# Decoder layer: forgetting attention, state-space mixer, convolutional gated FFN, per-layer embedding

A Trainium2 kernel in raw Bass, and a series of changes to it. Each change is traced through the code, then its result is given.

Weights stream from HBM through a ring of four slots: the sync engine loads a chunk into `w_raw`, the scalar engine makes `w_hi`, the vector engine makes the remainder `w_lo`, and the tensor engine multiplies into the eight PSUM banks. The counters `w_landed`, `w_hi_made`, `w_lo_made` and `w_used` order these four engines per chunk. Tables built by `plan` place the attention, state-space and normalisation steps between chunks, a fixed `LEAD` behind the tensor engine. GpSimd builds the masks and, for each of four norms, the sum of squares of the residual `xT`. The FFN runs in `Fori` loops whose unit steps (convolution, SiLU, product, hi and lo parts) are pinned to chunk indices by `UNIT_AT`, and the last FFN group is finished inside the first chunks of the down projection.

## The inputs

The reference program's inputs, by name, type and shape:

~~~text
x: float32 [1, 256, 2048]
p: float32 [1, 1, 256, 256]
mix_norm_w: float32 [1, 2048]
w_in: float32 [1, 2048, 5664]
fox_forget_bias: float32 [1, 16]
ssd_conv_w: float32 [1, 4, 1536]
ssd_conv_b: float32 [1, 1536]
ssd_dt_bias: float32 [1, 16]
ssd_A_log: float32 [1, 16]
ssd_D: float32 [1, 16]
ssd_norm_w: float32 [1, 1024]
w_out: float32 [1, 2048, 2048]
ffn_norm_w: float32 [1, 2048]
w_gate_up: float32 [1, 2048, 11264]
ffn_conv_w: float32 [1, 3, 5632]
ffn_conv_b: float32 [1, 5632]
w_down: float32 [1, 5632, 2048]
ple_norm_w: float32 [1, 2048]
w_ple_gate: float32 [1, 2048, 2048]
w_ple_proj: float32 [1, 256, 2048]
final_norm_w: float32 [2048]
~~~

## The kernel

This version passes the check below. Parts that the changes do not touch are left out, as marked.

~~~python
from contextlib import ExitStack
import concourse.bass as bass
from concourse import mybir
F32 = mybir.dt.float32
F32R = mybir.dt.float32r
BF16 = mybir.dt.bfloat16
ALU = mybir.AluOpType
ACT = mybir.ActivationFunctionType
AX_X = mybir.AxisListType.X
P = 128
EPS = 1e-6
MASKED = -1e30
RING = 4
CHUNK = 1024
COLS = 512
MT = COLS // P
CONV_STEPS = 9
GATE_STEPS = 7
SOFTPLUS_STEPS = 16
def build(nc, x, p, mix_norm_w, w_in, fox_forget_bias, ssd_conv_w, ssd_conv_b, ssd_dt_bias, ssd_A_log,
          ssd_D, ssd_norm_w, w_out, ffn_norm_w, w_gate_up, ffn_conv_w, ffn_conv_b, w_down, ple_norm_w,
          w_ple_gate, w_ple_proj, final_norm_w, out):
    _, T, D = x.shape
    TT = T // P
    KD = D // P
    DP = p.shape[3]
    H = fox_forget_bias.shape[1]
    W = ssd_norm_w.shape[1]
    HD = W // H
    WT = W // P
    CW = ssd_conv_w.shape[2]
    GN = (CW - W) // 2
    G = GN // P
    CT = CW // P
    F = ffn_conv_w.shape[2]
    FT = F // P
    KC = ssd_conv_w.shape[1]
    KF = ffn_conv_w.shape[1]
# ... lines 39 to 48 left out
        def __init__(self, name, view, col, operand, banks, chunks, by_token=False):
            self.name, self.view, self.col, self.operand = name, view, col, operand
            self.banks, self.chunks, self.by_token = banks, chunks, by_token
    SET_A, SET_B, SET_C, SET_D = (2, 3), (4, 5), (0, 1), (6, 7)
    KP = KD // 2
# ... lines 54 to 60 left out
    NG = F // COLS
    n_ffn = len(front)
    n_down = n_ffn + NG * KD
    KDN = FT // 2
    NDN = D // COLS
# ... lines 66 to 72 left out
    assert n_ffn % RING == 0 and n_down % RING == 0 and n_ple % RING == 0 and NG % 2 == 1 and KDN % RING == 2
    def last_of(steps, base):
        return {g.name: base + i for i, (g, c) in enumerate(steps)}
    done = last_of(front, 0) | last_of(tail, n_ple)
    ctx = ExitStack()
    with ctx:
        def sb(name, shape, dt=F32):
            return ctx.enter_context(nc.sbuf_tensor(name, shape, dt))
        def sem(name):
            return ctx.enter_context(nc.semaphore(name))
# ... lines 83 to 98 left out
        def at(name, shape, dt=F32, offset=None):
            size = 4 if dt != BF16 else 2
            for n in shape[1:]:
                size *= n
            offset = top[0] if offset is None else offset
            top[0] = max(top[0], (offset + size + 31) // 32 * 32)
            assert arena + top[0] <= nc.sbuf_usable_end, (name, arena + top[0], nc.sbuf_usable_end)
            return nc.alloc_sbuf_tensor_at(name, shape, dt, offset=arena + offset)
# ... lines 107 to 151 left out
        ps = ctx.enter_context(nc.psum_tensor("ps", [P, 8, 512], F32))
        MIXW, FFNW, PLEW, FINW = (slice(i * KD, (i + 1) * KD) for i in range(4))
# ... lines 154 to 192 left out
        def load_chunk(sp, n, src, q=0):
            if n >= RING:
                sp.wait_ge(w_lo_made, n + RING * q - RING + 1)
            sp.dma_start(w_raw[:, n % RING, :].rearrange("p (a c) -> p a c", a=2), src).then_inc(w_landed[n % RING], 16)
        def make_hi(act, n, q=0):
            act.wait_ge(w_landed[n % RING], 16 * (n // RING + q + 1))
            if n >= RING:
                act.wait_ge(w_used, n + RING * q - RING + 1)
            act.activation(w_hi[:, n % RING, :], w_raw[:, n % RING, :], ACT.Copy).then_inc(w_hi_made, 1)
        def make_lo(dve, n, q=0):
            dve.wait_ge(w_hi_made, n + RING * q + 1)
            dve.tensor_tensor(w_lo[:, n % RING, :], w_raw[:, n % RING, :], w_hi[:, n % RING, :],
                              ALU.subtract).then_inc(w_lo_made, 1)
        def chunk_of(g, c):
            return g.view[:, 2 * c:2 * c + 2, g.col:g.col + COLS]
# ... lines 208 to 217 left out
        def pair_tiles(first, last):
            return [(kk, m, first and kk == 0, last and kk == 1) for kk in range(2) for m in range(MT)]
        down_banks = (SET_B, SET_D, SET_C, SET_A)
        def ple_banks(i):
            return ((SET_B, SET_D), (SET_C, SET_A))[i % 2]
# ... lines 223 to 240 left out
        evacuated |= {f"k{i}": (dve_evac, 2 + i + 1) for i in range(2)}
        evacuated |= {n: (act_evac, i + 1) for i, n in enumerate(("v0", "v1", "z0", "z1"))}
        evacuated |= {n: (conv_step, CONV_STEPS * (2 * i + 1) + 1) for i, n in enumerate(("bc", "x0", "x1"))}
        NORM = KD // 2
        evacuated |= {f"o{i}": (x_new, NORM + 2 * i + 2) for i in range(NDN)}
        evacuated |= {f"dn{i}": (x_new, 2 * NORM + 2 * i + 2) for i in range(NDN)}
        bank_user = {}
        def wait_banks(pe, name, banks):
            waits = {}
            for b in banks:
                if b in bank_user:
                    s, val = bank_user[b]
                    waits[s.name] = (s, max(val, waits.get(s.name, (s, 0))[1]))
                bank_user[b] = evacuated[name]
            for s, val in waits.values():
                pe.wait_ge(s, val)
        LEAD = 3
        end = {g.name: done[g.name] for g in in_groups + out_groups}
        pe_after, act_after, dve_after = {}, {}, {}
        def after(table, n, what, *args):
            table.setdefault(n, []).append((what, args))
        def plan():
            def all_after(n, name, *args):
                after(pe_after, n, name, *args)
                after(act_after, n + LEAD, name, *args)
                after(dve_after, n + LEAD, name, *args)
            all_after(end["q0"], "stats0")
            for g in in_groups[:-1]:
                after(act_after, end[g.name] + LEAD, "leave", g)
                after(dve_after, end[g.name] + LEAD, "leave", g)
            all_after(end["q1"], "fd")
            all_after(end["k0"], "cums")
            all_after(end["bc"] + 3, "cb", 0)
            all_after(end["bc"] + 5, "cb", 1)
            all_after(end["x1"] + 3, "turn_xs")
            a0 = end["v1"] + 2
            span = end["x1"] + 1 - a0
            for i in range(H + 2):
                all_after(a0 + i * span // (H + 1), "fox", i)
            all_after(end["x1"] + 2, "turn_fox")
            b0 = end["x1"] + 4
            for i in range(H + 1):
                all_after(b0 + i * 15 // 16, "ssd", i)
            last = len(in_groups) * KP - 1
            assert b0 + H * 15 // 16 >= last
            after(act_after, end["z1"] + LEAD, "leave", in_groups[-1])
            after(dve_after, end["z1"] + LEAD, "leave", in_groups[-1])
            all_after(b0 + H * 15 // 16 + 1, "gate")
            for g in ("o0", "o1", "o2"):
                i = int(g[1])
                after(act_after, end[g] + LEAD, "leave_out", i)
                after(dve_after, end[g] + LEAD, "leave_out", i)
        plan()
        STATS1_AT = 11
        UNIT_AT = (3, 6)
        STATS2_AT = 7
        group_end = [(KP + 1) * (i + 1) - 1 for i in range(NDN - 1)]
        ple_leave_at = {n + LEAD: i for i, n in enumerate(group_end)}
        ple_scale_at = {n + LEAD + 1: i for i, n in enumerate(group_end)}
        turn_out_at = {n + LEAD + 1: i for i, n in enumerate(group_end)}
        copy_out_at = {n + LEAD + 3: i for i, n in enumerate(group_end)}
        def run(table, n, steps):
            for name, args in table.get(n, ()):
                if name in steps:
                    steps[name](*args)
        def flush(table, n, steps):
            for m in sorted(k for k in table if k >= n):
                run(table, m, steps)
        S_BANKS = (0, 1)
        TURN_BANK, SPARE_BANK = 6, 7
        @block.sync
        def _(sp):
            def param_rows(dst_tile, at_row, src, n):
                sp.dma_start(par_rows[at_row:at_row + n, dst_tile, :], src.rearrange("(r p) -> r p", p=P)).then_inc(par_landed, 16)
            row = 0
            for src, n in ((mix_norm_w[0], KD), (ffn_norm_w[0], KD), (ple_norm_w[0], KD), (final_norm_w, KD),
                           (ssd_norm_w[0], WT), (ssd_conv_b[0], CT), (ffn_conv_b[0], FT)):
                param_rows(0, row, src, n)
                row += n
            for i in range(KC):
                param_rows(1, i * CT, ssd_conv_w[0, i], CT)
            param_rows(1, KC * CT, ffn_conv_w[0, 0], FT)
            param_rows(2, 0, ffn_conv_w[0, 1], FT)
            param_rows(2, FT, ffn_conv_w[0, 2], FT)
            for t in range(TT):
                sp.dma_start(xtok[:, t, :], x[0, t * P:(t + 1) * P, :]).then_inc(x_landed, 16)
            for n in range(2):
                load_chunk(sp, n, chunk_of(*front[n]))
            sp.dma_start(ptok[:, :, :], p[0, 0].rearrange("(t p) c -> p t c", p=P)).then_inc(p_landed, 16)
            with nc.allow_non_contiguous_dma(reason="the forget and dt columns of w_in are 16 wide"):
                sp.dma_start(w_fd[:, :, 0:H], win_v[:, :, c_f:c_f + H]).then_inc(fd_landed, 16)
                sp.dma_start(w_fd[:, :, H:2 * H], win_v[:, :, c_dt:c_dt + H]).then_inc(fd_landed, 16)
                column = lambda a: a[0].rearrange("(h a) -> h a", a=1)
                sp.dma_start(fdc[0:H, 0:1], column(fox_forget_bias)).then_inc(small_landed, 16)
                sp.dma_start(fdc[H:2 * H, 0:1], column(ssd_dt_bias)).then_inc(small_landed, 16)
                sp.wait_ge(consts_made, 1)
                sp.dma_start(fdc[H:2 * H, 2:3], column(ssd_A_log)).then_inc(alog_landed, 16)
            sp.dma_start(d_all[:, :], ssd_D[0:1, :].to_broadcast([P, H])).then_inc(small_landed, 16)
            for n in range(2, len(front)):
                load_chunk(sp, n, chunk_of(*front[n]))
            gu = wgu_v.rearrange("p k (a n) -> p k a n", a=2)
            for k in range(KD):
                load_chunk(sp, n_ffn + k, gu[:, k, :, 0:COLS])
            with sp.Fori(0, NG // 2) as i:
                for j in range(2):
                    for k in range(KD):
                        load_chunk(sp, n_ffn + (1 + j) * KD + k,
                                   gu[:, k, :, bass.ds(i * (2 * COLS) + (1 + j) * COLS, COLS)], i * (2 * KD // RING))
            for g in range(NDN):
                n0 = n_down + g * KDN
                cols = slice(g * COLS, (g + 1) * COLS)
                for c in range(2):
                    load_chunk(sp, n0 + c, wdn_v[:, 2 * c:2 * c + 2, cols])
                with sp.Fori(0, KDN // RING) as q:
                    for j in range(RING):
                        load_chunk(sp, n0 + 2 + j, wdn_v[:, bass.ds(q * (2 * RING) + 2 * (2 + j), 2), cols], q)
            for i, (g, c) in enumerate(tail):
                load_chunk(sp, n_ple + i, chunk_of(g, c))
            out_v = out[0].rearrange("(t p) n -> p t n", p=P)
            for i in range(TT * NDN):
                t, j = i // NDN, i % NDN
                sp.wait_ge(out_final, i + 1)
                sp.dma_start(out_v[:, t, j * COLS:(j + 1) * COLS], out_tok[:, t, j * COLS:(j + 1) * COLS]).then_inc(stored, 16)
            sp.wait_ge(stored, 16 * TT * NDN)
        @block.gpsimd
        def _(pool):
            steps = [0]
            def link(ins):
                steps[0] += 1
                ins.then_inc(pool_step, 1)
            def linked():
                pool.wait_ge(pool_step, steps[0])
            def select(dst, src, keep, fill, base, per_partition, per_column, n):
                return pool.affine_select(out=dst, in_=src, compare_op=keep, fill=fill, base=base,
                                          pattern=[[per_column, n]], channel_multiplier=per_partition)
            pool.memset(fdc[:, 2:3], 0.0).then_inc(consts_made, 1)
            link(pool.memset(ident[:, :], 0.0))
            link(pool.memset(sel_f[:, :], 0.0))
            link(pool.memset(fdc[:, 1:2], -1.0))
            link(pool.memset(fdw[:, 0, :], 1.0))
            link(pool.memset(mask_q[:, :], 0.0))
            link(pool.memset(mask_s[:, :], 0.0))
            pool.memset(eps[:, :], EPS).then_inc(consts_made, 1)
            linked()
            select(ident[:, :], ident[:, :], ALU.not_equal, 1.0, 0, 1, -1, P).then_inc(consts_made, 1)
            pool.memset(ones[:, :], 1.0).then_inc(consts_made, 1)
            link(select(sel_f[:, :], sel_f[:, :], ALU.not_equal, 1.0, 0, 1, -1, 2 * H))
            linked()
            select(sel_f[:, :], sel_f[:, :], ALU.not_equal, 1.0, -2 * H, 1, -1, 2 * H).then_inc(masks_made, 1)
            select(fdc[:, 1:2], fdc[:, 1:2], ALU.is_ge, 1.0, H - 1, -1, 0, 1).then_inc(masks_made, 1)
            select(fdw[:, 0, P:P + 1], fdw[:, 0, P:P + 1], ALU.is_ge, 0.0, H - 1, -1, 0, 1).then_inc(masks_made, 1)
            select(mask_q[:, :], mask_q[:, :], ALU.is_ge, MASKED, 0, 1, -1, P).then_inc(masks_made, 1)
            select(mask_s[:, :], mask_s[:, :], ALU.is_ge, MASKED, 0, -1, 1, P).then_inc(masks_made, 1)
            pool.wait_ge(masks_made, 5)
            for i, half in enumerate((kE[P // 2:P, :, :], kO[0:P // 2, :, :], conv_in[:, :, 0:4])):
                pool.memset(half, 0.0).then_inc(masks_made, 1)
                pool.wait_ge(masks_made, 6 + i)
            for norm in range(4):
                if norm == 1:
                    pool.wait_ge(a_exp, 1)
                    select(fdc[:, 3:4], fdc[:, 3:4], ALU.is_ge, 1.0, -H, 1, 0, 1).then_inc(a_ready, 1)
                for b in range(KD // 2):
                    pool.wait_ge(x_new, norm * (KD // 2) + b + 1)
                    if b == 0 and norm > 0:
                        pool.wait_ge(sums_made, norm)
                    pair = xT[:, 2 * b:2 * b + 2, :]
                    if b == 0:
                        link(pool.tensor_tensor(sumsq[:, :, :], pair, pair, ALU.mult))
                        continue
                    linked()
                    link(pool.tensor_tensor(sq[:, :, :], pair, pair, ALU.mult))
                    linked()
                    ins = pool.tensor_tensor(sumsq[:, :, :], sumsq[:, :, :], sq[:, :, :], ALU.add)
                    if b == KD // 2 - 1:
                        ins.then_inc(squares_made, 1)
                    else:
                        link(ins)
        @block.tensor
        def _(pe):
            pe.wait_ge(consts_made, 4)
            pe.wait_ge(par_landed, 16 * 14)
            for i, r in enumerate(par_spans):
                mm = pe.transpose(ps[:, 0, i * P:i * P + r], par_rows[0:r, i, :], ident[0:r, 0:r])
            mm.then_inc(par_turned, 1)
            for b in range(KD // 2):
                bank = (b + 2) % 8
                if b == 0:
                    pe.wait_ge(x_landed, 16 * TT)
                if bank == 0:
                    pe.wait_ge(par_copied, 1)
                for kk in range(2):
                    for t in range(TT):
                        k = 2 * b + kk
                        mm = pe.transpose(ps[:, bank, kk * T + t * P:kk * T + t * P + P],
                                          xtok[:, t, k * P:(k + 1) * P], ident[:, :])
                mm.then_inc(x_turned, 1)
            def turn_p():
                pe.wait_ge(p_landed, 16)
                pe.wait_ge(x_new, 7)
                for kk in range(2):
                    for t in range(TT):
                        mm = pe.transpose(ps[:, 0, kk * T + t * P:kk * T + t * P + P],
                                          ptok[:, t, kk * P:(kk + 1) * P], ident[:, :])
                mm.then_inc(p_turned, 1)
            def stats(norm, bank, columns=True, rows_=True):
                pe.wait_ge(squares_made, norm + 1)
                if rows_:
                    for j in range(2):
# ... lines 449 to 456 left out
            def stats0():
                turn_p()
                pe.wait_ge(x_new, KD // 2)
                stats(0, SPARE_BANK)
            def fd():
                pe.wait_ge(wfd_scaled, 1)
                for k in range(KD):
                    mm = pe.matmul(ps[0:2 * H, TURN_BANK, 0:T], w_fd[:, k, :], xT[:, k, :],
                                   start=k == 0, stop=k == KD - 1)
                mm.then_inc(fd_ready, 1)
            def cums():
                pe.wait_ge(fd_step, SOFTPLUS_STEPS)
                pe.wait_ge(root_made, 1)
                for t in range(TT):
                    mm = pe.transpose(ps[:, SPARE_BANK, t * 2 * H:(t + 1) * 2 * H],
                                      fdw[:, 6, t * P:(t + 1) * P], ident[0:2 * H, 0:2 * H])
                mm.then_inc(dt_turned, 1)
            def cb(g):
                if g == 0:
                    pe.wait_ge(silu_made, 2)
                    pe.wait_ge(dt_copied, 1)
                else:
                    pe.wait_ge(cb_copied, g)
                for s, l0, width, dst in ((0, 0, T, 0), (1, P, P, T)):
# ... lines 481 to 554 left out
            def turn_xs():
                pe.wait_ge(silu_made, 6)
                pe.wait_ge(y_made, H)
                pe.wait_ge(mix_lo_made, WT // 2)
                for i, (t, half) in enumerate((t, half) for t in range(TT) for half in range(2)):
                    for j in range(4):
                        mm = pe.transpose(ps[:, (0, 1, 6, 7)[i], j * P:(j + 1) * P],
                                          xsT[:, 4 * half + j, t * P:(t + 1) * P], ident[:, :])
                    mm.then_inc(xs_turned, 1)
# ... lines 564 to 573 left out
            def turn_fox():
                pe.wait_ge(y_made, H)
                turn_y(y_fox, 0, 0)
            def gate():
                pe.wait_ge(y_normed, TT)
                turn_y(z, 0, WT // 2)
            steps = dict(stats0=stats0, fd=fd, cums=cums, cb=cb, fox=fox, ssd=ssd, turn_xs=turn_xs,
                         turn_fox=turn_fox, gate=gate)
            for n, (g, c) in enumerate(front):
                if n == 0:
                    pe.wait_ge(x_new, 4)
                if c == 0:
# ... lines 586 to 588 left out
                    if g.name == "o3":
                        pe.wait_ge(mix_lo_made, WT)
                if g.name == "q0":
                    pe.wait_ge(h_lo_made, 2 * c + 2)
# ... lines 593 to 597 left out
            def ffn_chunk(n, k, half, q=0):
                return multiply(pe, n, lambda _: hHi[:, k, :], lambda _: hLo[:, k, :],
                                [(k, m, k == 0, k == KD - 1) for m in range(2 * MT)],
                                [4 * half + b for b in range(4)], q)
# ... lines 602 to 618 left out
            for g in range(NDN):
                n0 = n_down + g * KDN
                def chunk(j, q, first=False, last=False):
                    at_ = (lambda t, k: t[:, 2 * j + k, :]) if isinstance(q, int) else \
                        (lambda t, k: t[:, bass.ds(q * (2 * RING) + (2 * j + k), 1), :])
                    return multiply(pe, n0 + j, lambda k: at_(actHi, k), lambda k: at_(actLo, k),
                                    pair_tiles(first, last), down_banks[g], q)
                pe.wait_ge(ffn_lo, 2 * (NG - 1) if g == 0 else 2 * NG)
                for j in range(2):
                    chunk(j, 0, first=j == 0)
# ... lines 629 to 635 left out
            def turn_out(i):
                gate_banks, _ = ple_banks(i)
                pe.wait_ge(ple_scaled, MT * (i + 1))
                pe.wait_ge(ple_step, 4 * (i + 1))
                for t in range(TT):
                    for m in range(MT):
                        mm = pe.transpose(ps[:, gate_banks[t], m * P:(m + 1) * P],
                                          finT[:, MT * i + m, t * P:(t + 1) * P], ident[:, :])
                    mm.then_inc(out_turned, 1)
# ... lines 645 to 665 left out
        def _(act):
            def copy(dst, src, scale=1.0):
                return act.activation(dst, src, ACT.Copy, scale=scale)
            def make_h(norm, k, gain):
                act.wait_ge(x_new, norm * NORM + k // 2 + 1)
                copy(hHi[:, k, :], xT[:, k, :], gain[:, k:k + 1]).then_inc(h_hi_made, 1)
            def stats(norm, bank, a=0, b=T):
                act.wait_ge(sums_made, norm + 1)
                act.activation(root[:, a:b], ps[:, bank, a:b], ACT.Sqrt, bias=eps[:, :], scale=1.0 / D).then_inc(root_made, 1)
            def leave(g):
# ... lines 676 to 685 left out
                for t in range(TT):
                    dst = (v if g.name[0] == "v" else z)[:, t, half * COLS:(half + 1) * COLS]
                    ins = act.activation(dst, ps[:, g.banks[t], :], ACT.Copy if g.name[0] == "v" else ACT.Silu,
                                         scale=rms_col[:, t:t + 1])
                ins.then_inc(act_evac, 1)
            def p_hi():
                act.wait_ge(p_turned, 1)
                copy(pHi[:, :, :], ps[:, 0, :]).then_inc(p_hi_made, 1)
            def stats0():
                p_hi()
                stats(0, SPARE_BANK, 0, T + TT)
            def fd():
                act.wait_ge(fd_step, 2)
                act.activation(fdw[:, 2, :], fdw[:, 1, :], ACT.Abs).then_inc(fd_abs, 1)
                act.wait_ge(fd_abs, 1)
                act.activation(fdw[:, 3, :], fdw[:, 2, :], ACT.Exp, scale=-1.0).then_inc(fd_exp, 1)
                act.wait_ge(alog_landed, 16)
                act.activation(fdc[:, 3:4], fdc[:, 2:3], ACT.Exp).then_inc(a_exp, 1)
            def fox(i):
                if i >= 1 and i <= H:
# ... lines 706 to 710 left out
                if i < H:
                    h = i
                    act.wait_ge(max_made, 2 * h + 2)
                    if h >= 2:
                        act.wait_ge(prob_turned, h - 1)
                    for t, (a, b) in enumerate(((0, P), (P, 3 * P))):
                        act.activation(prob[:, h % 2, a:b], ps[:, S_BANKS[h % 2], a:b], ACT.Exp,
                                       bias=neg_max[:, h, t:t + 1], accum_out=row_sum[:, h, t:t + 1]).then_inc(prob_made, 1)
            def ssd(i):
                if i < H:
                    h = i
                    act.wait_ge(e_ready, h + 1)
                    if h >= 2:
                        act.wait_ge(m_made, h - 1)
                    act.activation(decay[:, h % 2, :], ps[:, S_BANKS[h % 2], 0:3 * P], ACT.Exp).then_inc(decay_made, 1)
            def turn_fox():
                for b in range(WT // 2):
                    act.wait_ge(y_turned, b + 1)
                    copy(mixHi[:, 2 * b:2 * b + 2, :], ps[:, 6 + b % 2, :]).then_inc(mix_hi_made, 1)
            def gate():
# ... lines 731 to 734 left out
                act.activation(y_root[:, :], ssq[:, :], ACT.Sqrt, bias=eps[:, :], scale=1.0 / W).then_inc(y_root_made, 1)
                for b in range(WT // 2):
                    act.wait_ge(y_turned, WT // 2 + b + 1)
                    for kk in range(2):
                        k = 2 * b + kk
                        copy(mixHi[:, WT + k, :], ps[:, 6 + b % 2, kk * T:(kk + 1) * T],
                             par_ssdn[:, k:k + 1]).then_inc(mix_hi_made, 1)
            def leave_out(i):
                for k in range(MT * i, MT * (i + 1)):
                    make_h(1, k, par_ffn)
            steps = dict(leave=leave, stats0=stats0, fd=fd, fox=fox, ssd=ssd, turn_fox=turn_fox, gate=gate,
                         leave_out=leave_out)
            act.wait_ge(par_copied, 1)
            act.wait_ge(consts_made, 4)
            for n in range(len(front)):
# ... lines 750 to 755 left out
                make_hi(act, n_ffn + k)
                run(act_after, n_ffn + k, steps)
                if k == LEAD:
                    leave_out(NDN - 1)
                if k == STATS1_AT + LEAD:
                    stats(1, 4)
            def ffn_unit_silu(u):
                act.wait_ge(ffn_step, u * GATE_STEPS + GATE_STEPS)
                act.activation(silu_g[:, :, :], gate_out[:, :, :], ACT.Silu).then_inc(ffn_silu, 1)
            def ffn_unit_hi(u):
                act.wait_ge(ffn_act, u + 1)
                dst = actHi[:, 2 * u:2 * u + 2, :] if isinstance(u, int) else actHi[:, bass.ds(u * 2, 2), :]
                copy(dst, gate_out[:, :, :]).then_inc(ffn_hi, 1)
            with act.Fori(0, NG // 2) as i:
                for j in range(2):
                    for k in range(KD):
                        make_hi(act, n_ffn + (1 + j) * KD + k, i * (2 * KD // RING))
                        for b in range(2):
                            if k == UNIT_AT[b]:
                                ffn_unit_silu(i * 4 + (2 * j + b))
                            if k == UNIT_AT[b] + 1:
                                ffn_unit_hi(i * 4 + (2 * j + b))
            for g in range(NDN):
                n0 = n_down + g * KDN
                peeled = 10 if g == 0 else 6
                for c in range(peeled):
                    make_hi(act, n0 + c)
                    if g == 0:
                        for b in range(2):
                            if c == UNIT_AT[b]:
                                ffn_unit_silu(2 * (NG - 1) + b)
                            if c == UNIT_AT[b] + 1:
                                ffn_unit_hi(2 * (NG - 1) + b)
                    elif c == LEAD:
                        for k in range(MT * (g - 1), MT * g):
                            make_h(2, k, par_ple)
                with act.Fori(0, (KDN - peeled) // RING) as q:
                    for j in range(RING):
                        make_hi(act, n0 + peeled + j, q)
            def ple_sigmoid(i):
                for b in range(2):
                    act.wait_ge(ple_step, 4 * i + b + 1)
                    act.activation(pg_sig[:, b, :, :], pg_in[:, b, :, :], ACT.Sigmoid).then_inc(ple_sig, 1)
            def ple_scale(i):
                for k in range(MT * i, MT * (i + 1)):
                    act.wait_ge(x_new, 3 * NORM + k // 2 + 1)
                    copy(finT[:, k, :], xT[:, k, :], par_fin[:, k:k + 1]).then_inc(ple_scaled, 1)
            def copy_out(i):
                gate_banks, _ = ple_banks(i)
                for t in range(TT):
                    act.wait_ge(out_turned, TT * i + t + 1)
                    copy(out_tok[:, t, i * COLS:(i + 1) * COLS], ps[:, gate_banks[t], :]).then_inc(out_copied, 1)
# ... lines 808 to 822 left out
        def _(dve):
            def make_h(norm, k, gain):
                dve.wait_ge(h_hi_made, norm * KD + k + 1)
                dve.scalar_tensor_tensor(hLo[:, k, :], xT[:, k, :], gain[:, k:k + 1], hHi[:, k, :],
                                         ALU.mult, ALU.subtract).then_inc(h_lo_made, 1)
            def add_to_residual(norm, i, banks):
                for b in range(2):
                    k = MT * i + 2 * b
                    dve.tensor_tensor(xT[:, k:k + 2, :], ps[:, banks[b], :].rearrange("p (a t) -> p a t", a=2),
                                      xT[:, k:k + 2, :], ALU.add).then_inc(x_new, 1)
            def stats(norm):
                dve.wait_ge(root_made, norm + 1)
                if norm == 0:
                    dve.reciprocal(rms_col[:, :], root[:, T:T + TT])
                if norm == 3:
                    dve.reciprocal(rms_col[:, :], root[:, T:T + TT]).then_inc(rms_made, 1)
                    return
                for j in range(2):
                    ins = dve.reciprocal(rms[:, j, :], root[:, 0:T])
                ins.then_inc(rms_made, 1)
                dve.wait_ge(rms_made, norm + 1)
            pair = lambda bank: ps[:, bank, :].rearrange("p (a t) -> p a t", a=2)
            def conv_bank(u, bank):
                ch = WT + 2 * u if u < 2 else 2 * (u - 2)
                base = CONV_STEPS * u
                if u >= 1:
                    dve.wait_ge(conv_step, base)
                dve.tensor_tensor(conv_in[:, :, 4:4 + T], pair(bank), rms[:, :, :], ALU.mult).then_inc(conv_step, 1)
                if u >= 2:
                    dve.wait_ge(silu_made, u - 1)
                dve.wait_ge(conv_step, base + 1)
                dst = conv_out[:, u % 2, :, :]
                for e in range(2):
                    dve.tensor_scalar(dst[:, e, :], conv_in[:, e, 4:4 + T], par_cw[KC - 1][:, ch + e:ch + e + 1],
                                      par_cb[:, ch + e:ch + e + 1], ALU.mult, ALU.add).then_inc(conv_step, 1)
                for back in range(1, KC):
                    for e in range(2):
                        dve.wait_ge(conv_step, base + 2 * back + e)
                        dve.scalar_tensor_tensor(dst[:, e, :], conv_in[:, e, 4 - back:4 - back + T],
                                                 par_cw[KC - 1 - back][:, ch + e:ch + e + 1], dst[:, e, :],
                                                 ALU.mult, ALU.add).then_inc(conv_step, 1)
            def leave(g):
# ... lines 865 to 868 left out
                for b in range(2):
# ... lines 870 to 882 left out
                    if b == 1:
                        ins.then_inc(dve_evac, 1)
            def stats0():
                dve.wait_ge(p_hi_made, 1)
                dve.tensor_tensor(pLo[:, :, :], pair(0), pHi[:, :, :], ALU.subtract).then_inc(p_lo_made, 1)
                stats(0)
            def fd():
                count = [0]
                def link(ins):
                    count[0] += 1
                    ins.then_inc(fd_step, 1)
                    dve.wait_ge(fd_step, count[0])
                w = lambda i: fdw[:, i, :]
# ... lines 896 to 912 left out
                assert count[0] == SOFTPLUS_STEPS
                dve.wait_ge(a_ready, 1)
                link(dve.tensor_scalar(w(7), w(6), fdc[:, 3:4], -1.0, ALU.mult, ALU.mult))
                link(dve.tensor_tensor_scan(w(1), w(0), w(7), 0.0, ALU.mult, ALU.add))
# ... lines 917 to 924 left out
            def cums():
                dve.wait_ge(dt_turned, 1)
                dve.tensor_copy(dt_tok[:, :, :], ps[:, SPARE_BANK, 0:TT * 2 * H].rearrange("p (t h) -> p t h", t=TT)).then_inc(dt_copied, 1)
            def cb(g):
                dve.wait_ge(cb_ready, g + 1)
                dve.tensor_copy(cbT[:, g, :], ps[:, SPARE_BANK, 0:3 * P]).then_inc(cb_copied, 1)
            def fox(i):
# ... lines 932 to 940 left out
                if i < H:
                    h = i
                    dve.wait_ge(s_ready, h + 1)
                    for t, (a, b) in enumerate(((0, P), (P, 3 * P))):
                        dve.reduce_max(neg_max[:, h, t:t + 1], ps[:, S_BANKS[h % 2], a:b], AX_X, negate=True).then_inc(max_made, 1)
            def ssd(i):
# ... lines 947 to 958 left out
            def turn_xs():
                for i, (t, half) in enumerate((t, half) for t in range(TT) for half in range(2)):
                    dve.wait_ge(xs_turned, i + 1)
                    cols = xs[:, t, half * COLS:(half + 1) * COLS]
# ... lines 963 to 969 left out
            def turn_fox():
                for b in range(WT // 2):
                    dve.wait_ge(mix_hi_made, b + 1)
                    dve.tensor_tensor(mixLo[:, 2 * b:2 * b + 2, :], pair(6 + b % 2), mixHi[:, 2 * b:2 * b + 2, :],
                                      ALU.subtract).then_inc(mix_lo_made, 1)
            def gate():
# ... lines 976 to 980 left out
                dve.wait_ge(y_rms_made, 1)
                for t in range(TT):
                    dve.tensor_scalar(z[:, t, :], z[:, t, :], y_rms[:, t:t + 1], None, ALU.mult).then_inc(y_normed, 1)
                for b in range(WT // 2):
                    dve.wait_ge(mix_hi_made, WT // 2 + 2 * b + 2)
                    for kk in range(2):
                        k = 2 * b + kk
                        ins = dve.scalar_tensor_tensor(mixLo[:, WT + k, :], ps[:, 6 + b % 2, kk * T:(kk + 1) * T],
                                                       par_ssdn[:, k:k + 1], mixHi[:, WT + k, :], ALU.mult, ALU.subtract)
                    ins.then_inc(mix_lo_made, 1)
            def leave_out(i):
                dve.wait_ge(w_used, done[f"o{i}"] + 1)
                add_to_residual(1, i, out_groups[i].banks)
                for k in range(MT * i, MT * (i + 1)):
                    make_h(1, k, par_ffn)
            steps = dict(leave=leave, stats0=stats0, fd=fd, cums=cums, cb=cb, fox=fox, ssd=ssd, turn_xs=turn_xs,
                         turn_fox=turn_fox, gate=gate, leave_out=leave_out)
            dve.wait_ge(par_turned, 1)
            for i, r in enumerate(par_spans):
                ins = dve.tensor_copy(par[:, i, 0:r], ps[:, 0, i * P:i * P + r])
            ins.then_inc(par_copied, 1)
            for n in range(len(front)):
                if n < NORM:
                    dve.wait_ge(x_turned, n + 1)
                    dve.tensor_copy(xT[:, 2 * n:2 * n + 2, :], pair((n + 2) % 8)).then_inc(x_new, 1)
                    for k in (2 * n, 2 * n + 1):
                        make_h(0, k, par_mix)
                make_lo(dve, n)
                if n == NORM:
                    dve.wait_ge(fd_landed, 32)
                    dve.wait_ge(par_copied, 1)
                    dve.tensor_tensor(w_fd[:, :, :], w_fd[:, :, :], par_mix.unsqueeze(2).to_broadcast([P, KD, 2 * H]),
                                      ALU.mult).then_inc(wfd_scaled, 1)
                run(dve_after, n, steps)
            for k in range(KD):
                make_lo(dve, n_ffn + k)
                run(dve_after, n_ffn + k, steps)
                if k == LEAD:
                    leave_out(NDN - 1)
                    dve.memset(gate_in[:, :, :, 0:4], 0.0).then_inc(ffn_out, 1)
                if k == STATS1_AT + LEAD:
                    stats(1)
            def ffn_unit_conv(u, half, b):
                reg = not isinstance(u, int)
                ch = lambda t, e: t[:, bass.ds(u * 2 + e, 1)] if reg else t[:, 2 * u + e:2 * u + e + 1]
                base = u * GATE_STEPS
                buf = gate_in[:, b, :, :]
                dve.tensor_tensor(buf[:, :, 4:4 + T], pair(4 * half + b), rms[:, :, :], ALU.mult).then_inc(ffn_step, 1)
                dve.wait_ge(ffn_step, base + 1)
                if reg or u > 0:
                    dve.wait_ge(ffn_hi, u)
                for e in range(2):
                    dve.tensor_scalar(gate_out[:, e, :], buf[:, e, 4:4 + T], ch(par_fw[KF - 1], e), ch(par_fb, e),
                                      ALU.mult, ALU.add).then_inc(ffn_step, 1)
                for back in range(1, KF):
                    for e in range(2):
                        dve.wait_ge(ffn_step, base + (2 * back + e))
                        dve.scalar_tensor_tensor(gate_out[:, e, :], buf[:, e, 4 - back:4 - back + T],
                                                 ch(par_fw[KF - 1 - back], e), gate_out[:, e, :],
                                                 ALU.mult, ALU.add).then_inc(ffn_step, 1)
            def ffn_unit_act(u, half, b):
                dve.tensor_tensor(up[:, :, :], pair(4 * half + 2 + b), rms[:, :, :], ALU.mult).then_inc(ffn_out, 1)
                dve.wait_ge(ffn_out, u + 2)
                dve.wait_ge(ffn_silu, u + 1)
                dve.tensor_tensor(gate_out[:, :, :], up[:, :, :], silu_g[:, :, :], ALU.mult).then_inc(ffn_act, 1)
            def ffn_unit_lo(u):
                dve.wait_ge(ffn_hi, u + 1)
                sl = slice(2 * u, 2 * u + 2) if isinstance(u, int) else bass.ds(u * 2, 2)
                dve.tensor_tensor(actLo[:, sl, :], gate_out[:, :, :], actHi[:, sl, :], ALU.subtract).then_inc(ffn_lo, 1)
            def ffn_steps(k, u0, half, group_end):
                for b in range(2):
                    u = u0 + b
                    if k == UNIT_AT[b]:
                        if b == 0:
                            dve.wait_ge(w_used, group_end)
                        ffn_unit_conv(u, half, b)
                    if k == UNIT_AT[b] + 1:
                        ffn_unit_act(u, half, b)
                    if k == UNIT_AT[b] + 2:
                        ffn_unit_lo(u)
            with dve.Fori(0, NG // 2) as i:
                for j in range(2):
                    for k in range(KD):
                        make_lo(dve, n_ffn + (1 + j) * KD + k, i * (2 * KD // RING))
                        ffn_steps(k, i * 4 + 2 * j, j, i * (2 * KD) + (n_ffn + (1 + j) * KD))
            for g in range(NDN):
                n0 = n_down + g * KDN
                peeled = 10 if g == 0 else 6
                for c in range(peeled):
                    make_lo(dve, n0 + c)
                    if g == 0:
                        ffn_steps(c, 2 * (NG - 1), 0, n_down)
                    elif c == LEAD:
                        dve.wait_ge(w_used, n0)
                        add_to_residual(2, g - 1, down_banks[g - 1])
                        for k in range(MT * (g - 1), MT * g):
                            make_h(2, k, par_ple)
                with dve.Fori(0, (KDN - peeled) // RING) as q:
                    for j in range(RING):
                        make_lo(dve, n0 + peeled + j, q)
            def ple_leave(i):
                gate_banks, _ = ple_banks(i)
                dve.wait_ge(w_used, n_ple + (KP + 1) * (i + 1))
                for b in range(2):
                    dve.tensor_tensor(pg_in[:, b, :, :], pair(gate_banks[b]), rms[:, :, :], ALU.mult).then_inc(ple_step, 1)
            def ple_add(i):
                _, proj_banks = ple_banks(i)
                for b in range(2):
                    dve.wait_ge(ple_sig, 2 * i + b + 1)
                    dve.tensor_tensor(pg_in[:, b, :, :], pair(proj_banks[b]), pg_sig[:, b, :, :], ALU.mult).then_inc(ple_step, 1)
                for b in range(2):
                    k = MT * i + 2 * b
                    dve.wait_ge(ple_step, 4 * i + 2 + b + 1)
                    dve.tensor_tensor(xT[:, k:k + 2, :], xT[:, k:k + 2, :], pg_in[:, b, :, :], ALU.add).then_inc(x_new, 1)
# ... lines 1095 to 1116 left out
_INS = ["x", "p", "mix_norm_w", "w_in", "fox_forget_bias", "ssd_conv_w", "ssd_conv_b", "ssd_dt_bias", "ssd_A_log",
        "ssd_D", "ssd_norm_w", "w_out", "ffn_norm_w", "w_gate_up", "ffn_conv_w", "ffn_conv_b", "w_down",
        "ple_norm_w", "w_ple_gate", "w_ple_proj", "final_norm_w"]
def kernel(**inputs):
# ... lines 1121 to 1125 left out
    for name in _INS:
        a = np.ascontiguousarray(inputs[name])
        arrays[f"in_{name}"] = a
        args.append(nc.dram_tensor(f"in_{name}", a.shape, mybir.dt.from_np(a.dtype), kind="ExternalInput").ap())
    out = nc.dram_tensor("out_x", arrays["in_x"].shape, F32, kind="ExternalOutput").ap()
# ... lines 1131 to 1134 left out
~~~

## The check

Each version is built for the chip and then run in the instruction-level simulator with its race detector on. The run must end, and the outputs must be finite and agree with the reference within bounds. A version can fail by a data race (a PSUM bank conflict among them), a semaphore race, a deadlock, NaN or inf, wrong values, a read of memory that it has not written, or a refusal by the build. The simulator fills memory that was never written with NaN and refuses most reads of bytes that still belong to an earlier tile.

## Change 1, to the kernel above

This one passes the check and is taken as given; a later change starts from it.

~~~diff
--- before.py
+++ after.py
@@ -292,7 +292,8 @@
                 after(dve_after, end[g] + LEAD, "leave_out", i)
         plan()
         STATS1_AT = 11
-        UNIT_AT = (3, 6)
+        UNIT_AT = (3, 9)
+        U_CONV, U_TAPS, U_SILU, U_ACT, U_HI, U_LO = range(6)
         STATS2_AT = 7
         group_end = [(KP + 1) * (i + 1) - 1 for i in range(NDN - 1)]
         ple_leave_at = {n + LEAD: i for i, n in enumerate(group_end)}
@@ -771,20 +772,20 @@
                     for k in range(KD):
                         make_hi(act, n_ffn + (1 + j) * KD + k, i * (2 * KD // RING))
                         for b in range(2):
-                            if k == UNIT_AT[b]:
+                            if k == UNIT_AT[b] + U_SILU:
                                 ffn_unit_silu(i * 4 + (2 * j + b))
-                            if k == UNIT_AT[b] + 1:
+                            if k == UNIT_AT[b] + U_HI:
                                 ffn_unit_hi(i * 4 + (2 * j + b))
             for g in range(NDN):
                 n0 = n_down + g * KDN
-                peeled = 10 if g == 0 else 6
+                peeled = 18 if g == 0 else 6
                 for c in range(peeled):
                     make_hi(act, n0 + c)
                     if g == 0:
                         for b in range(2):
-                            if c == UNIT_AT[b]:
+                            if c == UNIT_AT[b] + U_SILU:
                                 ffn_unit_silu(2 * (NG - 1) + b)
-                            if c == UNIT_AT[b] + 1:
+                            if c == UNIT_AT[b] + U_HI:
                                 ffn_unit_hi(2 * (NG - 1) + b)
                     elif c == LEAD:
                         for k in range(MT * (g - 1), MT * g):
@@ -1032,6 +1033,11 @@
                 for e in range(2):
                     dve.tensor_scalar(gate_out[:, e, :], buf[:, e, 4:4 + T], ch(par_fw[KF - 1], e), ch(par_fb, e),
                                       ALU.mult, ALU.add).then_inc(ffn_step, 1)
+            def ffn_unit_taps(u, b):
+                reg = not isinstance(u, int)
+                ch = lambda t, e: t[:, bass.ds(u * 2 + e, 1)] if reg else t[:, 2 * u + e:2 * u + e + 1]
+                base = u * GATE_STEPS
+                buf = gate_in[:, b, :, :]
                 for back in range(1, KF):
                     for e in range(2):
                         dve.wait_ge(ffn_step, base + (2 * back + e))
@@ -1054,9 +1060,11 @@
                         if b == 0:
                             dve.wait_ge(w_used, group_end)
                         ffn_unit_conv(u, half, b)
-                    if k == UNIT_AT[b] + 1:
+                    if k == UNIT_AT[b] + U_TAPS:
+                        ffn_unit_taps(u, b)
+                    if k == UNIT_AT[b] + U_ACT:
                         ffn_unit_act(u, half, b)
-                    if k == UNIT_AT[b] + 2:
+                    if k == UNIT_AT[b] + U_LO:
                         ffn_unit_lo(u)
             with dve.Fori(0, NG // 2) as i:
                 for j in range(2):
@@ -1065,7 +1073,7 @@
                         ffn_steps(k, i * 4 + 2 * j, j, i * (2 * KD) + (n_ffn + (1 + j) * KD))
             for g in range(NDN):
                 n0 = n_down + g * KDN
-                peeled = 10 if g == 0 else 6
+                peeled = 18 if g == 0 else 6
                 for c in range(peeled):
                     make_lo(dve, n0 + c)
                     if g == 0:
~~~

## Change 2, on top of change 1

~~~diff
--- before.py
+++ after.py
@@ -778,7 +778,7 @@
                                 ffn_unit_hi(i * 4 + (2 * j + b))
             for g in range(NDN):
                 n0 = n_down + g * KDN
-                peeled = 18 if g == 0 else 6
+                peeled = 10 if g == 0 else 6
                 for c in range(peeled):
                     make_hi(act, n0 + c)
                     if g == 0:
~~~

The change sets the scalar engine's `peeled` for the first down group to 10, leaving the vector engine's at 18. Two things are to be checked: whether `ffn_unit_silu` and `ffn_unit_hi` are issued for both last units so that `ffn_silu` and `ffn_hi` reach the awaited counts, and whether `make_hi` and `make_lo` still cover the same chunks in the same order.

In the version it starts from, unit 1 of the last group has `UNIT_AT[1]` = 9, so `ffn_unit_silu` is due at `c == 11` and `ffn_unit_hi` at `c == 13`. The scalar engine's `c` now stops at 9, so it issues only unit 0's calls, at 5 and 7. `ffn_silu` ends at `2 * (NG - 1)` + 1 = `2 * NG - 1`. The vector engine still reaches `c == 12`, where `ffn_unit_act` for `u` = `2 * NG - 1` executes `dve.wait_ge(ffn_silu, u + 1)` and asks for `2 * NG`.

`KDN % RING == 2`, and both 10 and 18 leave remainder 2, so `make_hi` and `make_lo` each still cover chunks 0 to `KDN - 1` in order. That place holds.

The vector engine parks after `make_lo(dve, n0 + 12)`, with `w_lo_made` at `n0 + 13`. The load of `n0 + 17` needs `n0 + 14`, so the sync engine parks, and the scalar engine's `make_hi` of that chunk waits on `w_landed` for ever. The missing `ffn_unit_hi` would stop `ffn_unit_lo` at `c == 14`, but the wait at 12 comes first.

Verdict: it deadlocks.

Result: the version deadlocked.

~~~text
DeadlockException: Deadlock detected!
simulate(): machine quiescent with 12 timeline(s) still parked — deadlock:
  The program has branches, so an instruction said to be still to come may never run.
  Core 0: DVE is stuck at I-10930 (TensorTensor, kernel.py:1051): ffn_silu (Sem173) is 21 and must be >= 22. Everything found on this core that adds to it has run; ACT I-9118 (Activation, kernel.py:765) is the last in program order.
  Core 0: ACT is stuck at I-9165 (RegisterAlu, just before kernel.py:201): w_landed1 (Sem101) is 1248 and must be >= 1264. SP I-713 (DMACopy, kernel.py:196) adds 16 on each pass of its loop, and SP is stuck in that loop at I-11298; 13 more instructions would add to it.
  Core 0: PL is stuck at I-1113 (EventSemaphore, just before kernel.py:409): x_new (Sem122) is 16 and must be >= 17. DVE I-10967 (TensorTensor,
~~~

## Change 3, to the kernel above

~~~diff
--- before.py
+++ after.py
@@ -395,10 +395,9 @@
             for i, half in enumerate((kE[P // 2:P, :, :], kO[0:P // 2, :, :], conv_in[:, :, 0:4])):
                 pool.memset(half, 0.0).then_inc(masks_made, 1)
                 pool.wait_ge(masks_made, 6 + i)
+            pool.wait_ge(a_exp, 1)
+            select(fdc[:, 3:4], fdc[:, 3:4], ALU.is_ge, 1.0, -H, 1, 0, 1).then_inc(a_ready, 1)
             for norm in range(4):
-                if norm == 1:
-                    pool.wait_ge(a_exp, 1)
-                    select(fdc[:, 3:4], fdc[:, 3:4], ALU.is_ge, 1.0, -H, 1, 0, 1).then_inc(a_ready, 1)
                 for b in range(KD // 2):
                     pool.wait_ge(x_new, norm * (KD // 2) + b + 1)
                     if b == 0 and norm > 0:
~~~

The change moves gpsimd's wait on `a_exp` and its `select` on `fdc[:, 3:4]` from the start of norm 1 to before the norm loop. Two things are to be checked: whether `a_exp` can be incremented before gpsimd has raised `squares_made` for norm 0, and whether the `select` stays ordered between the `Exp` that writes `fdc[:, 3:4]` and its reader behind `a_ready`.

The scalar engine raises `a_exp` in `fd`, which `plan` places `LEAD` chunks after `end["q1"]`. Its `stats0` comes earlier, after `end["q0"]`, and there `stats` executes `act.wait_ge(sums_made, norm + 1)`, asking for 1. The tensor engine's `stats` opens with `pe.wait_ge(squares_made, norm + 1)`, also 1. `squares_made` is raised only by the last `b` of GpSimd's norm loop, and GpSimd now stands before that loop at `pool.wait_ge(a_exp, 1)`. So `a_exp` cannot come before `squares_made`.

The `select` itself stays ordered: the `Exp` into `fdc[:, 3:4]` raises `a_exp`, GpSimd waits for it, and the vector engine reads the column behind `dve.wait_ge(a_ready, 1)`. Only its position is wrong.

The circle closes. GpSimd waits for `a_exp`; the scalar engine must leave `stats0` to reach it and waits for the sums; the tensor engine must have the squares to make those sums; the squares wait for GpSimd. With the scalar and vector engines parked in `stats0` as well, `w_lo_made` stops, so the loads stop and every engine stands still.

Verdict: it deadlocks.

Result: the version deadlocked.

~~~text
DeadlockException: Deadlock detected!
simulate(): machine quiescent with 44 timeline(s) still parked — deadlock:
  core 0 I-1036: parked on SemWait { wait: SyncWait { sync_type: semaphore, id: 144, ant_name: Some("a_exp"), wait_mode: sem_ge_imm, wait_value: Some(1), wait_reg: None }, receive_overhead_ns: 8 }
  core 0 I-1446: parked on DeviceAcquire { device: Engine { engine: PE, component: WAIT_STAGE }, role: OTHER, parts: DeviceParts { mask: 65535, mode: 0 } }
  core 0 I-1446: parked on SemWait { wait: SyncWait { sync_type: semaphore, id: 125, ant_name: Some("squares_made"), wait_mode: sem_ge_imm, wait_value: Some(1), wait_reg: None }, receive_overhead_ns: 29 }
  core 0 I-1447: parked on DeviceAcquire { device: Engine { engine: PE, component: WAIT_STAGE }, role: OTHER, parts: DeviceParts { mask: 65535, mode: 0 } }
[cut]
~~~

## Change 4, to the kernel above

~~~diff
--- before.py
+++ after.py
@@ -996,9 +996,7 @@
             steps = dict(leave=leave, stats0=stats0, fd=fd, cums=cums, cb=cb, fox=fox, ssd=ssd, turn_xs=turn_xs,
                          turn_fox=turn_fox, gate=gate, leave_out=leave_out)
             dve.wait_ge(par_turned, 1)
-            for i, r in enumerate(par_spans):
-                ins = dve.tensor_copy(par[:, i, 0:r], ps[:, 0, i * P:i * P + r])
-            ins.then_inc(par_copied, 1)
+            dve.tensor_copy(par[:, :, :], ps[:, 0, 0:3 * P].rearrange("p (i r) -> p i r", i=3)).then_inc(par_copied, 1)
             for n in range(len(front)):
                 if n < NORM:
                     dve.wait_ge(x_turned, n + 1)
~~~

The change replaces the vector engine's three `par_spans` copies from `ps` bank 0 into `par` with one copy of all `3 * P` columns. Two things are to be checked: whether every column of `ps[:, 0, 0:3 * P]` has been written by the transposes before `par_turned`, and whether `par[:, :, :]` matches the rearranged source so that each span lands where it did.

Transpose `i` writes columns `i * P` to `i * P + r` of bank 0, with `r` from `par_spans`, and reads rows `0:r` of `par_rows`. Tile 0 is loaded with `4 * KD + WT + CT + FT` rows. Rows are partitions, so that total is no more than 128. `D` is four groups of 512, so `KD` is 16 and `FT` is at most 64 - `WT` - `CT`. Tile 2 is loaded with `2 * FT` rows, fewer than 128, and a longer span would have read unloaded rows in the kernel above. Columns `2 * P + 2 * FT` to `3 * P` are therefore unwritten: the token transposes start in bank 2 and return to bank 0 only behind `pe.wait_ge(par_copied, 1)`. The new copy reads `ps[:, 0, 0:3 * P]` right after `par_turned`, so it reads those columns, which the check refuses.

The rearranged source puts column `i * P + r` at `[i, r]`, where the three copies put it, so placement holds. A chip would copy leftover PSUM data into columns of `par` that the span copies never filled, and no parameter would change; only the simulator's rule is broken.

Verdict: it reads memory that it has not written, or goes out of bounds.

Result: the version read memory that it had not written, or went out of bounds.

~~~text
RuntimeError: Attempt to read data for psum tensor ps (id: 1) accessed memory that's partially uninitialized
~~~
